# A change to a kernel

A Trainium2 kernel in raw Bass. Each change is traced through the code before it is run; then its result is given, and at the end why.

## The inputs

From the reference program:

~~~python
D_MODEL = 1024
BATCH = 1
SEQ = 1024
DEPTH = 2
DEC_BATCH = 1
DEC_SEQ = 32
PAST_LEN = 512
CHUNK = 64
QBLOCK = 128
HEAD_DIM = 64
ROPE_THETA = 10000.0
EPS = 1e-6
NEG = -1e30
A_HEADS = 4
A_KV_HEADS = 2
A_GROUP = A_HEADS // A_KV_HEADS
WINDOW = 128
B_HEADS = 4
B_SUB = HEAD_DIM // 2
C_HEADS = 4
C_NOPE = 64
C_ROPE = 32
C_QK = C_NOPE + C_ROPE
C_V = 64
C_Q_RANK = 256
C_KV_RANK = 128
M_HEADS = 4
N_MEM = 256
D_FF = 2816
CONV_W = 3
MIX_WIDTH = A_HEADS * HEAD_DIM + B_HEADS * HEAD_DIM + C_HEADS * C_V + M_HEADS * HEAD_DIM
IN_SIZES = (A_HEADS * HEAD_DIM, A_KV_HEADS * HEAD_DIM, A_KV_HEADS * HEAD_DIM,
            2 * B_HEADS * B_SUB, 2 * B_HEADS * B_SUB, B_HEADS * HEAD_DIM,
            C_Q_RANK, C_KV_RANK, C_ROPE, M_HEADS * HEAD_DIM)
IN_COLS = sum(IN_SIZES)
kernel_name = "hybrid_stream_encoder_step"
~~~

The reference program's inputs, by name, type and shape:

~~~text
x_prompt: float32 [1, 1024, 1024]
x_sample: float32 [1, 32, 1024]
cache_a_k: float32 [2, 1, 128, 2, 64]
cache_a_v: float32 [2, 1, 128, 2, 64]
cache_b_k: float32 [2, 1, 512, 8, 32]
cache_b_v: float32 [2, 1, 512, 4, 64]
cache_c_kv: float32 [2, 1, 512, 128]
cache_c_pe: float32 [2, 1, 512, 32]
cache_mem_k: float32 [2, 1, 256, 4, 64]
cache_mem_v: float32 [2, 1, 256, 4, 64]
state_conv: float32 [2, 1, 2, 5632]
mem_prompt: float32 [1, 256, 1024]
norm1_g: float32 [2, 1024]
w_in: float32 [2, 1024, 1952]
a_qn_g: float32 [2, 64]
a_kn_g: float32 [2, 64]
a_sinks: float32 [2, 4]
b_qn_g: float32 [2, 32]
b_kn_g: float32 [2, 32]
b_lambda: float32 [2, 4, 32]
b_subln_g: float32 [2, 64]
c_cq_g: float32 [2, 256]
c_ckv_g: float32 [2, 128]
c_wuq: float32 [2, 256, 384]
c_wukv: float32 [2, 128, 512]
c_qn_g: float32 [2, 96]
c_kn_g: float32 [2, 96]
m_norm_g: float32 [2, 1024]
m_wkv: float32 [2, 1024, 512]
m_qn_g: float32 [2, 64]
m_kn_g: float32 [2, 64]
w_o: float32 [2, 1024, 1024]
norm2_g: float32 [2, 1024]
f_win: float32 [2, 1024, 5632]
f_conv_w: float32 [2, 3, 5632]
f_conv_b: float32 [2, 5632]
f_wout: float32 [2, 2816, 1024]
~~~

## The kernel

This version passes the check below. Parts that the changes do not touch are left out, as marked.

~~~python
import concourse.bass as bass
from concourse import mybir
F32 = mybir.dt.float32
F32R = mybir.dt.float32r
ALU = mybir.AluOpType
ACT = mybir.ActivationFunctionType
AX = mybir.AxisListType
P = 128
DEPTH, D, SEQ, DEC, PAST = 2, 1024, 1024, 32, 512
KC = D // P
T = SEQ + DEC
PT_TILES = SEQ // P
# ... lines 13 to 20 left out
NMEM = 256
# ... lines 22 to 24 left out
def build_program(nc, I, O, consts):
    nc_alloc = nc.alloc_sbuf_tensor_at
    base0 = 16512
    R_C = base0
    R_H = R_C + 11520
    R_X = R_H + 2 * KC * T * 4
    R_Q = R_X + KC * T * 4
    R_V = R_Q + KC * T * 4
    R_W = R_V + 13 * 256 * 4
    R_END = 229344
    names = [0]
    class Region:
        def __init__(self, start, end):
            self.at, self.end = start, end
        def take(self, name, shape, dtype=F32):
            n = 4
            for s in shape[1:]:
                n *= s
            names[0] += 1
            t = nc_alloc(f"{name}_{names[0]}", list(shape), dtype, offset=self.at)
            self.at += (n + 31) // 32 * 32
            assert self.at <= self.end, (name, self.at - self.end)
            return t
# ... lines 48 to 50 left out
        def take(self, name, shape, dtype=F32):
            n = 4
            for s in shape[1:]:
                n *= s
            for r in self.regions:
                if r.at + (n + 31) // 32 * 32 <= r.end:
                    return r.take(name, shape, dtype)
            raise AssertionError(name)
# ... lines 59 to 93 left out
    R_W2 = R_W + 5120
    kb_s = Region(R_W + 24576, R_END).take("kb_s", [P, 8, PAST + DEC], F32R)
    kc_s = Region(R_W2, R_END).take("kc_s", [P, 8, PAST + DEC], F32R)
    ps = nc.alloc_psum_tensor("ps", [P, 8, 512], F32)
# ... lines 98 to 101 left out
    def sem(name):
        all_sems.append(nc.alloc_semaphore(name))
        return all_sems[-1]
    class S:
# ... lines 106 to 156 left out
        mem_squared = sem("mem_squared")
        mem_root = sem("mem_root")
        mem_scaled = sem("mem_scaled")
        mem_turned = sem("mem_turned")
        mem_copied = sem("mem_copied")
        lam_summed = sem("lam_summed")
# ... lines 163 to 168 stand in the diff
        up_copied = sem("up_copied")
        conv_init = sem("conv_init")
        conv_done = sem("conv_done")
        silu_done = sem("silu_done")
        prod_done = sem("prod_done")
        act_hi = sem("act_hi")
# ... lines 175 to 186 left out
    def chain(eng, sem):
        count = [0]
        def link(ins):
            count[0] += 1
            ins.then_inc(sem, 1)
            eng.wait_ge(sem, count[0])
# ... lines 193 to 195 left out
    def setup():
# ... lines 197 to 200 left out
        with nc.Block() as block:
# ... lines 202 to 208 left out
            def _(sp):
                sp.dma_start(x_in[:, 0:PT_TILES, :], I["x_prompt"][0].rearrange("(t p) d -> p t d", p=P)).then_inc(S.data_loaded0, 16)
                sp.dma_start(x_in[0:DEC, PT_TILES, :], I["x_sample"][0]).then_inc(S.data_loaded1, 16)
                sp.dma_start(rope[:, 0:PT_TILES, :], consts["rope"].rearrange("(t p) c -> p t c", p=P)).then_inc(S.small_loaded, 16)
                sp.dma_start(rope[0:DEC, PT_TILES, :], consts["rope"][PAST:PAST + DEC, :]).then_inc(S.small_loaded, 16)
# ... lines 214 to 228 left out
            def _(act):
                for n, (k, g) in enumerate(groups):
                    act.wait_ge(S.tr_done, n + 1)
                    c = 512 if g < 2 else DEC
                    act.copy(x_t[:, k, 512 * g:512 * g + c], ps[:, n % 4, 0:c]).then_inc(S.tr_copied, 1)
# ... lines 234 to 248 left out
    def add_squares(dve, sq, k=None):
        for k in range(KC) if k is None else [k]:
# ... lines 251 to 253 left out
            else:
                dve.wait_ge(S.x_sq, k)
                dve.tensor_tensor(sumsq[:, :], sumsq[:, :], sq[:, k % 2, :], ALU.add).then_inc(S.x_sq, 1)
    POOL_LO = (1, 3, 5)
    class Norm:
# ... lines 259 to 277 left out
        def high(self, act, k):
            act.wait_ge(S.norm_h, k + 1)
            act.copy(h_hi[:, k, :], self.h[:, k % 2, :]).then_inc(S.norm_hi, 1)
        def low(self, eng, k, sem):
            eng.wait_ge(S.norm_hi, k + 1)
            eng.wait_ge(S.norm_h, k + 1)
            eng.tensor_tensor(h_lo[:, k, :], self.h[:, k % 2, :], h_hi[:, k, :].bitcast(F32), ALU.subtract).then_inc(sem, 1)
        def scaled(self, dve):
            for k in range(KC + 1):
                if k < KC:
# ... lines 288 to 291 left out
                    dve.scalar_tensor_tensor(self.h[:, k % 2, :], x_t[:, k, :], cols[:, 0, g:g + 1], self.rinv[:, :],
                                             ALU.mult, ALU.mult).then_inc(S.norm_h, 1)
# ... lines 294 to 298 left out
        def wait_low(self, eng, k):
            if k in POOL_LO:
                eng.wait_ge(S.norm_lo_pool, POOL_LO.index(k) + 1)
            else:
                eng.wait_ge(S.norm_lo, sum(1 for q in range(k + 1) if q not in POOL_LO))
    class FirstNorm(Norm):
# ... lines 305 to 320 left out
        def sync(self, sp):
            layer, rows = self.layer, self.rows
            cw = I["f_conv_w"][layer].rearrange("j (c p) -> j c p", p=P)
            c2 = 2 * FC
            sp.dma_start(rows[2 * c2:2 * c2 + 8, 0, :], I["norm1_g"][layer].rearrange("(c p) -> c p", p=P)).then_inc(S.par_loaded, 16)
            sp.dma_start(rows[0:c2, 0, :], cw[0]).then_inc(S.par_loaded, 16)
            sp.dma_start(rows[c2:2 * c2, 0, :], cw[1]).then_inc(S.par_loaded, 16)
            sp.dma_start(rows[2 * c2 + 8:2 * c2 + 16, 0, :], I["norm2_g"][layer].rearrange("(c p) -> c p", p=P)).then_inc(S.par_loaded, 16)
            sp.dma_start(rows[2 * c2 + 16:2 * c2 + 24, 0, :], I["m_norm_g"][layer].rearrange("(c p) -> c p", p=P)).then_inc(S.par_loaded, 16)
            sp.dma_start(self.mem[:, :, :], I["mem_prompt"][0].rearrange("(t p) d -> p t d", p=P)).then_inc(S.mem_loaded, 16)
        def sync_rest(self, sp):
            layer, rows = self.layer, self.rows
# ... lines 333 to 348 left out
        def columns(self, pe, n):
            pe.wait_ge(S.par_loaded, 5 * 16) if n == 0 else pe.wait_ge(S.rest_loaded, 9 * 16)
            r = self.NROW[n]
            pe.transpose(ps[:, 4 + n, 0:r], self.rows[0:r, n, :], ident[0:r, 0:r]).then_inc(S.cols_turned, 1)
# ... lines 353 to 368 left out
        def scalar(self, act):
# ... lines 370 to 376 left out
            act.activation(self.mrt[:, :], self.mss[:, :], ACT.Sqrt, scale=1.0 / D, bias=eps_c[:, 0:1]).then_inc(S.mem_root, 1)
            act.wait_ge(S.cols_turned, 1)
            act.copy(cols[:, 0, 0:self.NROW[0]], ps[:, 4, 0:self.NROW[0]]).then_inc(S.cols_copied, 1)
# ... lines 380 to 388 left out
            for n in (1, 2):
                act.wait_ge(S.cols_turned, n + 1)
                act.copy(cols[:, n, 0:self.NROW[n]], ps[:, 4 + n, 0:self.NROW[n]]).then_inc(S.cols_copied, 1)
            act.wait_ge(S.lam_summed, 1)
            act.activation(self.lexp[:, :], self.lsum[:, :], ACT.Exp).then_inc(S.lam_exp, 1)
        def vector(self, dve):
# ... lines 395 to 398 left out
            for t in range(2):
                dve.tensor_scalar(self.mem[:, t, :], self.mem[:, t, :], self.mri[:, t:t + 1], None, ALU.mult).then_inc(S.mem_scaled, 1)
# ... lines 401 to 407 left out
            dve.tensor_reduce(self.lsum[:, :], self.lprod[:, :, :], AX.X, ALU.add).then_inc(S.lam_summed, 1)
# ... lines 409 to 446 left out
    def pieces_stage(layer, pieces, start, loads=(), late_loads=(), norm=None, order=None, over_results=None, results_size=0,
# ... lines 448 to 468 left out
        if any(p.rope_first for p in normed):
# ... lines 470 to 480 left out
        G = order or [(p, s) for p in pieces for s in range(len(p.steps))]
        NG = len(G)
        at = {(id(p), s): g for g, (p, s) in enumerate(G)}
# ... lines 484 to 549 left out
        def wait_bank(eng, x):
            g = max(q for q in range(NG) if tr_n[q] <= x and tr_n[q + 1] > x)
            if G[g][0].after:
                eng.wait_ge(S.tr_low, a_i[g] + 1)
            else:
                eng.wait_ge(S.tr_copied, x + 1)
# ... lines 556 to 569 left out
        def first_high(act, kk):
            act.wait_ge(w_sem[kk], 16)
            act.copy(w_hi[:, 2 * kk:2 * kk + 2, :], w_raw[:, 2 * kk:2 * kk + 2, :]).then_inc(S.hi_done, 1)
        def first_low(dve, kk):
            dve.wait_ge(S.hi_done, kk + 1)
            dve.tensor_tensor(w_lo[:, 2 * kk:2 * kk + 2, :], w_raw[:, 2 * kk:2 * kk + 2, :],
                              w_hi[:, 2 * kk:2 * kk + 2, :].bitcast(F32), ALU.subtract).then_inc(S.lo_done, 1)
        if True:
            def sync(sp):
# ... lines 579 to 589 left out
                for to, src in loads:
                    sp.dma_start(to, src).then_inc(S.loads_done, 16)
# ... lines 592 to 595 left out
                for g, (p, s) in enumerate(G):
                    t0, nt, r = p.steps[s]
                    if p in w_pieces and s == 0:
# ... lines 599 to 601 left out
                        elif late_loads:
                            sp.wait_ge(S.lo_done, 4 * len(w_pieces))
                            for to, src in late_loads:
                                sp.dma_start(to, src).then_inc(S.data_loaded0, 16)
                    if p.v_out:
# ... lines 607 to 609 left out
                        for to, src in outs:
                            sp.dma_start(to, src).then_inc(S.v_out, 16)
                            n_v += 16
                    if results_out(g):
                        sp.wait_ge(S.res_done, n_i[g] + 1)
                        for to, src in results_out(g):
                            sp.dma_start(to, src).then_inc(res_sem[n_i[g] % 2], 16)
# ... lines 617 to 627 left out
            if True:
                def multiply(pe, g):
# ... lines 630 to 642 left out
                    if p.placed:
                        q, qs = p.placed(s)
                        pe.wait_ge(S.tr_copied, tr_n[at[id(q), qs] + 1])
# ... lines 646 to 660 left out
            def tensor(pe):
# ... lines 662 to 698 left out
                for g in range(NG):
# ... lines 700 to 703 left out
                    if joint and g == 0:
                        pe.wait_ge(S.o_copied, joint["outs"])
                    turn(g)
            def scalar(act):
                def split(p):
                    n = w_pieces.index(p)
                    for kk in range(4):
                        act.wait_ge(w_sem[kk], 16 * (n + 1))
                        act.copy(w_hi[:, 2 * kk:2 * kk + 2, :], stage[:, kk, :, :]).then_inc(S.hi_done, 1)
# ... lines 713 to 716 left out
                def take(g):
                    p, s = G[g]
                    if not p.computed:
                        return
                    t0, nt, r = p.steps[s]
                    n = n_i[g]
                    act.wait_ge(S.z_done, z_i[g] + 1)
                    if p.normed and n >= 2:
                        act.wait_ge(S.res_done, n - 1)
                    if p.v_out is None and p.cached is None and s == 0 and p.w_col is None:
                        act.wait_ge(S.loads_done, n_loads)
                        if late_loads and g > first_of[id(w_pieces[-1])]:
                            act.wait_ge(S.data_loaded0, 16 * len(late_loads))
                    bank = ps[0:r, z_bank + z_i[g] % 2, 0:nt * p.zw].rearrange("p (t c) -> p t c", c=p.zw)
                    zv = zs[0:r, n % 2, 0:nt * p.zsw].rearrange("p (t c) -> p t c", c=p.zsw) if p.normed else None
                    for to, src in p.copies(t0, nt, r, bank, zv):
                        last = act.copy(to, src)
                    last.then_inc(S.z_copied, 1)
                    if g in split_after:
                        split(split_after[g])
                    if not p.normed:
                        return
                    act.wait_ge(S.z_copied, z_i[g] + 1)
                    if p.rope_first or p.shared is not None:
                        act.wait_ge(S.pre_rotated, rot_i[g] + 1)
                    if n >= 1:
                        act.wait_ge(S.ss_done, n)
                    act.activation(sq[0:r, 0:nt * p.n_el].rearrange("p (t c) -> p t c", c=p.n_el),
                                   zv[:, :, 0:p.n_el], ACT.Square).then_inc(S.sq_done, 1)
# ... lines 746 to 755 left out
                def place(g):
# ... lines 757 to 763 left out
                    for n, (j, b, m) in enumerate(turned(g)):
                        x = tr_n[g] + n
                        act.wait_ge(S.tr_done, x + 1)
                        if p.after:
# ... lines 768 to 774 left out
                            else:
                                act.copy(hi, src).then_inc(S.tr_copied, 1)
# ... lines 777 to 783 left out
                        to = dst[0:p.bw, b0 + b:b0 + b + m, c:c + r] if b0 is not None else dst[0:p.bw, c:c + r].unsqueeze(1)
                        act.copy(to, ps[0:p.bw, 4 + x % 4, 0:m * P].rearrange("p (m c) -> p m c", c=P)[:, :, 0:r]
                                 ).then_inc(S.tr_copied, 1)
                def high(g):
# ... lines 788 to 795 left out
                    act.copy(hi, src).then_inc(S.act_hi, 1)
# ... lines 797 to 812 left out
            def vector(dve):
# ... lines 814 to 816 left out
                def split(p):
                    n = w_pieces.index(p)
                    for kk in range(4):
                        dve.wait_ge(S.hi_done, 4 * n + kk + 1)
                        dve.tensor_tensor(w_lo[:, 2 * kk:2 * kk + 2, :], stage[:, kk, :, :],
                                          w_hi[:, 2 * kk:2 * kk + 2, :].bitcast(F32), ALU.subtract).then_inc(S.lo_done, 1)
# ... lines 823 to 825 left out
                for p in normed:
                    if p.scale is not None:
                        n = p.bw if p.late_gain else P
                        dve.tensor_scalar(p.gain_t[0:n, :], p.gain_t[0:n, :], p.scale, None, ALU.mult).then_inc(S.gain_scaled, 1)
# ... lines 830 to 854 left out
                def sum_squares(g):
# ... lines 856 to 865 left out
                    dve.tensor_reduce(ss[0:r, n % 2, 0:nt * p.H], sq[0:r, 0:nt * n_el].rearrange("p (g c) -> p g c", c=p.hd),
                                      AX.X, ALU.add).then_inc(S.ss_done, 1)
                def results(g):
# ... lines 869 to 886 left out
                    if p.late_gain:
                        dve.tensor_tensor(res[0:r, n % 2, 0:nt * n_el].rearrange("p (t h d) -> p t h d", t=nt, d=hd),
                                          zv[:, :, 0:n_el].rearrange("p t (h d) -> p t h d", d=hd),
                                          ri[0:r, 0:gh].rearrange("p (t h) -> p t h", t=nt).unsqueeze(3).broadcast_to([r, nt, H, hd]),
                                          ALU.mult).then_inc(S.res_done, 1)
# ... lines 892 to 908 left out
                def low(g):
# ... lines 910 to 918 left out
                    dve.tensor_tensor(lo, src, hi.bitcast(F32), ALU.subtract).then_inc(S.fin_done, 1)
                def low_turned(g):
# ... lines 921 to 928 left out
                    else:
                        dve.tensor_tensor(lo, src, hi.bitcast(F32), ALU.subtract).then_inc(S.tr_low, 1)
# ... lines 931 to 939 left out
            def gpsimd(pool):
# ... lines 941 to 944 left out
                for i, g in enumerate(steps):
                    p, s = G[g]
                    t0, nt, r = p.steps[s]
                    if p.shared is not None:
# ... lines 949 to 952 left out
                        else:
                            q, qs = producer
                            pool.wait_ge(S.res_done, n_i[at[id(q), qs]] + 1)
# ... lines 956 to 970 left out
                    pool.tensor_tensor(a[:, :, 16:32], x2, cos, ALU.mult)
                    pool.tensor_tensor(b[:, :, 0:16], x2, nsin, ALU.mult)
                    pool.tensor_tensor(b[:, :, 16:32], x1, sin, ALU.mult).then_inc(S.pool_step, 1)
                    pool.wait_ge(S.pool_step, turned_steps)
                    pool.tensor_tensor(z[:, :, p.hd - 32:p.hd], a, b, ALU.add).then_inc(S.pre_rotated, 1)
        return Stage(sync=sync, tensor=tensor, scalar=scalar, vector=vector, gpsimd=gpsimd,
                     hooks=dict(weights=first_weights, gains=first_gains, high=first_high, low=first_low, multiply=multiply))
    PAIRS = [(2 * i, 2, P) for i in range(4)] + [(PT_TILES, 1, DEC)]
    SINGLES = [(t, 1, P) for t in range(PT_TILES)] + [(PT_TILES, 1, DEC)]
    def zs_copy(t0, nt, r, bank, zs):
        return [(zs, bank)]
    def frames(p_out, s_out, layer, pat="h d"):
        def f(t0, nt):
            if t0 < PT_TILES:
                return p_out[layer, 0, t0 * P:(t0 + nt) * P].rearrange(f"(t p) {pat} -> p t ({pat})", p=P) if pat != "c" else \
                    p_out[layer, 0, t0 * P:(t0 + nt) * P].rearrange("(t p) c -> p t c", p=P)
            o = s_out[layer, 0]
# ... lines 988 to 996 stand in the diff
        es = w.take("es", [P, 2, 4])
        rden = w.take("rden", [P, 4, 4])
        osb = w.take("osb", [P, 4, 2 * P])
        one_head = tok is not None
        NJ = len(jobs)
        pv_jobs = [j for j in range(NJ) if not diff or j % 2 == 1]
        NPV = len(pv_jobs)
        def segs(j):
            jb = jobs[j]
            out = []
            for i in range(len(jb["heads"])):
                c = 0
                while c < jb["keys"]:
                    n = min(P, jb["keys"] - c)
                    out.append((i, jb["tile0"] + c // P, i * 256 + c, n))
                    c += n
            return out
        def turn_groups(j):
            out, cur = [], []
            for n, sg in enumerate(segs(j)):
                if cur and (len(cur) == 4 or segs(j)[cur[0]][3] != sg[3]):
                    out.append(cur)
                    cur = []
                cur.append(n)
            out.append(cur)
            return out
        first_group = [0]
        for j in pv_jobs:
            first_group.append(first_group[-1] + len(turn_groups(j)))
        def n_out(p):
            return len(jobs[pv_jobs[p]]["out"])
        def take_out(eng, p):
            r = jobs[pv_jobs[p]]["rows"]
            t, h = p // 4, p % 4
            eng.wait_ge(S.pv_done, p + 1)
            if h == 0 and t >= 4:
                eng.wait_ge(o_sem[t % 4], 16 * (t // 4))
# ... lines 1034 to 1039 stand in the diff
        def short(j):
            return len(jobs[j]["heads"]) == 1 and jobs[j]["keys"] <= 512
        def banks(j):
            return [j % 4] if short(j) else [2 * (j % 2), 2 * (j % 2) + 1]
        def before(j):
            return max([i + 1 for i in range(j) if set(banks(i)) & set(banks(j))], default=0)
        def upto(j, far):
            last = min(j + far, NJ - 1)
            if last + 1 < NJ and all(short(i) for i in range(j, last + 2)):
# ... lines 1049 to 1052 left out
        else:
            sent = [16 * sum(n_out(x) for x in range(q, NPV, 4)) for q in range(4)]
        if True:
            def tensor(pe):
                def scores(j):
                    jb = jobs[j]
                    r, q0, k0, kn = jb["rows"], jb["q_col"], jb["k_col"], jb["keys"]
                    if before(j):
                        pe.wait_ge(S.exp_done, before(j))
                    for a, tiles in enumerate(jb["paired"]):
                        for m, (qt, kt) in enumerate(tiles):
                            for half in range(2):
                                rows = slice(64 * half, 64 * half + 64)
                                last = pe.matmul(ps[0:r, banks(j)[half], a * 256:a * 256 + kn], qt[rows, a, q0:q0 + r],
                                                 kt[rows, jb["k_blk"](a), k0:k0 + kn], start=(m == 0), stop=(m == len(tiles) - 1))
                    for i, h in enumerate([] if jb["paired"] else jb["heads"]):
                        for c in range(0, kn, 512):
                            n = min(512, kn - c)
                            col = i * 256 + c
                            out = ps[0:r, banks(j)[0] + col // 512, col % 512:col % 512 + n]
                            pairs = products(h)
                            for m, (qb, kb) in enumerate(pairs):
                                last = pe.matmul(out, q_st[0:nk, qb, q0:q0 + r], jb["k"][0:nk, jb["k_blk"] + kb, k0 + c:k0 + c + n],
                                                 start=(m == 0), stop=(m == len(pairs) - 1))
                    last.then_inc(S.s_done, 1)
                def turn(p):
                    j = pv_jobs[p]
                    r = jobs[j]["rows"]
                    if one_head and not diff:
                        pe.wait_ge(S.exp_done, j + 1)
                    else:
                        pe.wait_ge(S.p_ready, p + 1)
                    sg = segs(j)
# ... lines 1086 to 1092 stand in the diff
                                                ident[0:r, 0:r])
                        last.then_inc(S.pt_done, 1)
# ... lines 1095 to 1104 stand in the diff
                            last = pe.matmul(ps[0:r, 6 + p % 2, 0:64], pt[0:kn, p % 2, n, 0:r],
                                             v_of(kt)[0:kn, 64 * vh:64 * vh + 64], start=(n == 0), stop=(n == len(sg) - 1))
                        last.then_inc(S.pv_done, 1)
                        return
                    v_heads = jobs[j]["v_heads"]
                    for two in range(2):
                        its = [i for i, hp in enumerate(v_heads) if hp[0] // 2 == two]
                        its.sort(key=lambda i: v_heads[i][0])
                        mine = [[n for n, x in enumerate(sg) if x[0] == i] for i in its]
                        for m in range(len(mine[0])):
                            for i, blocks in zip(its, mine):
                                _, kt, _, kn = sg[blocks[m]]
                                hp = v_heads[i]
                                part = 64 * (hp[0] % 2)
                                last = pe.matmul(ps[part:part + 64, 6 + p % 2, two * P:two * P + r],
                                                 v_of(kt)[0:kn, 64 * hp[1]:64 * hp[1] + 64], pt[0:kn, p % 2, blocks[m], 0:r],
                                                 start=(m == 0), stop=(m == len(blocks) - 1))
                    last.then_inc(S.pv_done, 1)
                issued = 0
                p = 0
                for j in range(NJ + 1):
# ... lines 1126 to 1128 left out
                    if p < NPV and pv_jobs[p] == j - 1:
                        if nxt and p == NPV - 1:
                            pe.wait_ge(S.exp_done, NJ - 1)
# ... lines 1132 to 1139 left out
            def vector(dve):
# ... lines 1141 to 1143 left out
                def maximum(j):
                    jb = jobs[j]
                    r, kn, nh = jb["rows"], jb["keys"], len(jb["heads"])
# ... lines 1147 to 1155 left out
                    if sinks:
                        link(dve.tensor_reduce(mx[0:r, 0:nh], v, AX.X, ALU.max, negate=True))
                        link(dve.tensor_tensor(nm[0:r, j % 4, 0:nh], mx[0:r, 0:nh], negsink[0:r, :], ALU.min))
                        dve.tensor_tensor(es[0:r, j % 2, :], sink[0:r, :], nm[0:r, j % 4, 0:nh], ALU.add).then_inc(S.nm_done, 1)
                    else:
                        dve.tensor_reduce(nm[0:r, j % 4, 0:nh], v, AX.X, ALU.max, negate=True).then_inc(S.nm_done, 1)
                def divide(j):
                    jb = jobs[j]
                    r, kn, nh = jb["rows"], jb["keys"], len(jb["heads"])
# ... lines 1165 to 1167 left out
                    if sinks:
                        link(dve.tensor_tensor(rsum[0:r, j % 4, 0:nh], rsum[0:r, j % 4, 0:nh], es[0:r, j % 2, :], ALU.add))
# ... lines 1170 to 1174 left out
                    if not diff:
                        if j >= 4:
                            dve.wait_ge(S.o_copied, j - 3)
                        dve.reciprocal(rden[0:r, j % 4, 0:1], rsum[0:r, j % 4, 0:1]).then_inc(S.den_ready, 1)
                        dve.wait_ge(S.den_ready, j + 1)
                        return
                    q = j // 2
                    first, second = prob[0:r, (j - 1) % 4, 0:kn], prob[0:r, j % 4, 0:kn]
                    if q >= 4:
                        dve.wait_ge(S.o_copied, q - 3)
                    link(dve.reciprocal(rden[0:r, q % 4, 0:2].unsqueeze(2), rsum[0:r, (j - 1) % 4:(j - 1) % 4 + 2, 0:1]))
# ... lines 1186 to 1191 stand in the diff
                    if one_head:
                        take_out(dve, p)
                        return
                    jb = jobs[pv_jobs[p]]
                    r = jb["rows"]
                    dve.wait_ge(S.pv_done, p + 1)
                    if p >= 4:
                        dve.wait_ge(o_sem[p % 4], 16 * sum(n_out(x) for x in range(p % 4, p, 4)))
                    dve.tensor_copy(osb[:, p % 4, :].rearrange("p (h c) -> p h c", c=P)[:, :, 0:r],
                                    ps[:, 6 + p % 2, 0:2 * P].rearrange("p (h c) -> p h c", c=P)[:, :, 0:r]
                                    ).then_inc(S.o_copied, 1)
                seen = 0
                p = 0
                for j in range(NJ):
                    while seen <= upto(j, 1):
# ... lines 1207 to 1218 stand in the diff
                for j in range(NJ):
                    r, kn, nh = jobs[j]["rows"], jobs[j]["keys"], len(jobs[j]["heads"])
                    if nh > 1:
                        pool.wait_ge(S.den_ready, j + 1)
                        v = prob[0:r, j % 4, :].rearrange("p (h c) -> p h c", c=256)[:, :, 0:kn]
                        pool.tensor_tensor(v, v, rden[0:r, j % 2, 0:nh].unsqueeze(2).broadcast_to([r, nh, kn]),
                                           ALU.mult).then_inc(S.p_ready, 1)
            def scalar(act):
                def exponent(j):
                    jb = jobs[j]
                    r, kn, nh = jb["rows"], jb["keys"], len(jb["heads"])
                    act.wait_ge(S.nm_done, j + 1)
                    if j >= 4:
                        if diff and j % 2 == 0:
                            act.wait_ge(S.p_ready, (j - 4) // 2 + 1)
                        else:
                            act.wait_ge(S.pt_done, first_group[sum(1 for q in pv_jobs if q <= j - 4)])
                        if one_head and not diff:
                            act.wait_ge(S.den_ready, j - 3)
                    for i in range(nh):
                        col = i * 256
                        src = ps[0:r, banks(j)[0]:banks(j)[-1] + 1, :].rearrange("p a b -> p (a b)")[:, col:col + kn]
                        last = act.activation(prob[0:r, j % 4, col:col + kn], src, ACT.Exp, bias=nm[0:r, j % 4, i:i + 1],
# ... lines 1242 to 1245 left out
                def turned_copy(p):
                    j = pv_jobs[p]
                    r = jobs[j]["rows"]
                    sg = segs(j)
                    if p >= 2:
                        act.wait_ge(S.pv_done, p - 1)
                    for n, grp in enumerate(turn_groups(j)):
                        g = first_group[p] + n
                        act.wait_ge(S.pt_done, g + 1)
                        kn = sg[grp[0]][3]
# ... lines 1256 to 1264 stand in the diff
                        nxt.hooks["high"](act, j - at)
                    if p < NPV and pv_jobs[p] == j - 1:
                        turned_copy(p)
                        if diff and p >= 2:
                            take_out(act, p - 2)
                        p += 1
# ... lines 1271 to 1273 left out
            def sync(sp):
                if nxt:
                    nxt.hooks["gains"](sp)
                    if one_head:
                        sp.wait_ge(S.s_done, 8)
                    nxt.hooks["weights"](sp)
                if one_head:
                    for n, t in enumerate(tiles):
                        r = tile_rows(t)
                        sp.wait_ge(S.o_copied, 4 * n + 4)
                        sp.dma_start(o_tok_dram[t * P:t * P + r, tok:tok + 256], osb[0:r, n % 4, :]).then_inc(o_sem[n % 4], 16)
                    return
                for p in range(NPV):
                    jb = jobs[pv_jobs[p]]
                    sp.wait_ge(S.o_copied, p + 1)
# ... lines 1289 to 1344 left out
    def single_jobs(n_heads, v_head, k_s, tiles=range(TILES)):
        out = []
        for t in tiles:
            for h in range(n_heads):
                prompt = t < PT_TILES
                r = tile_rows(t)
                kn = (t + 1) * P if prompt else PAST + DEC
# ... lines 1352 to 1355 left out
    def quad_jobs(feat0, kind):
        out = []
        kh, kl = (ak_hi, ak_lo) if kind == "a" else (mk_hi, mk_lo)
        for t in range(TILES):
# ... lines 1360 to 1362 left out
            if kind == "a":
                if prompt:
                    tile0, kn = max(t - 1, 0), P if t == 0 else 2 * P
                    masks = [(lower, kn - 64, kn)] + ([(upper, 0, 64)] if t else [])
                    k_col = tile0 * P
                else:
                    tile0, kn, k_col = PT_TILES, P + DEC, SEQ
                v_heads = [(h, h // 2) for h in range(4)]
            else:
                tile0, kn, k_col = (0 if prompt else 2), NMEM, (0 if prompt else NMEM)
# ... lines 1373 to 1407 left out
    def pieces_b(layer):
# ... lines 1409 to 1411 left out
        def v_tiles(t0, nt):
# ... lines 1413 to 1416 left out
        bq = piece(PAIRS, w_col=COL["bq"], copies=zs_copy, zsw=256, H=8, hd=32, rope_half=16, gain=I["b_qn_g"][layer],
                   scale=32 ** -0.5, stack="hlhl", to=lambda t: (q_st, 0, t * P))
# ... lines 1419 to 1435 left out
    def pieces_a(layer):
        room = Regions(Region(R_W, R_W + 16384), Region(R_W + 20992, R_W + 24064), Region(R_W + 40960, R_VAM))
        kc = Region(R_W + 24064, R_W + 24576).take("kc", [P, P])
        def v_tiles(t0, nt):
# ... lines 1440 to 1474 left out
    def pieces_c(layer):
# ... lines 1476 to 1491 left out
        q_up = piece(SINGLES, product=q_product, placed=lambda s: (cq, s // 2), zw=384, zsw=384, copies=zs_copy, H=4, hd=96,
                     rope_first=True, gain=I["c_qn_g"][layer], scale=96 ** -0.5, stack="after96",
                     late_gain=True,
                     to=lambda t: (q_st[:, 0::2, :], q_st[:, 1::2, :], t * P))
# ... lines 1496 to 1499 left out
        def keys(steps, latents, shared, v_tile, placed, to):
# ... lines 1501 to 1509 left out
        pieces = [
# ... lines 1511 to 1514 left out
            keys([(t, 1, P) for t in range(4)] + [(4, 1, DEC)],
                 lambda t, r: ckv_s[:, t * P:t * P + r] if t < 4 else ckv_t[:, SEQ:T],
                 lambda s: (cpe_s[:, s, :], True, None) if s < 4 else (cpe_all[0:DEC, PT_TILES, :], False, (ckv, 4)),
# ... lines 1518 to 1523 left out
        order += [(p, s) for p in pieces[3:] for s in range(len(p.steps))]
        return pieces_stage(layer, pieces, R_W2, order=order, joint=FOUR_HEADS,
            loads=[(w_uq[:, :, :], I["c_wuq"][layer].rearrange("(k p) n -> p k n", p=P))],
            late_loads=[(w_ukv[:, :], I["c_wukv"][layer]),
                        (lat_in[:, :, :], I["cache_c_kv"][layer, 0].rearrange("(t p) c -> p t c", p=P)),
                        (cpe_s[:, :, :], I["cache_c_pe"][layer, 0].rearrange("(t p) c -> p t c", p=P))])
# ... lines 1530 to 1536 stand in the diff
                last = pe.matmul(ps[:, s0 + b, 0:BAND], lh, rh_[:, b * BAND:(b + 1) * BAND],
                                 start=(first_k and n == 0), stop=(last_k and n == 2))
        return last
    def w_o_block(layer):
        o_in = Region(R_Q, R_V).take("o_in", [P, 4, T])
        w = Region(R_Q + 16 * T, R_V)
# ... lines 1543 to 1547 left out
        w = Region(R_W, R_END)
# ... lines 1549 to 1559 left out
        def unit_columns(u):
            k, part = units[u]
            n = 512 if part < 2 else DEC
            return k, slice(512 * part, 512 * part + n), ps[:, 6 + u % 2, 0:n]
        with nc.Block() as block:
            @block.sync
            def _(sp):
# ... lines 1567 to 1574 left out
                def load_tokens(c, sem):
                    sp.dma_start(o_tok[:, 0:PT_TILES, c:c + 256],
                                 o_tok_dram[0:SEQ, c:c + 256].rearrange("(t p) c -> p t c", p=P)).then_inc(sem, 16)
                    sp.dma_start(o_tok[0:DEC, PT_TILES, c:c + 256], o_tok_dram[SEQ:T, c:c + 256]).then_inc(sem, 16)
# ... lines 1579 to 1590 left out
            def _(act):
                def split_w(m):
# ... lines 1593 to 1595 left out
                    act.copy(w_hi[:, m % 3, :, :], stage[:, m % 2, :, :]).then_inc(S.act_hi, 1)
                def high(i):
                    act.wait_ge(f_sem[i], 16)
                    act.copy(h_hi[:, by_feature[i], :], o_in[:, i, :]).then_inc(S.hi_done, 1)
                def unit_high(u):
# ... lines 1601 to 1604 left out
                    else:
                        act.copy(h_hi[:, k, c], src).then_inc(S.tr_copied, 1)
# ... lines 1607 to 1612 left out
                for rows, tiles in b_parts:
                    act.activation(b_sq[rows, tiles, :], o_tok[rows, tiles, 0:256], ACT.Square).then_inc(S.sq_done, 1)
                high(3)
                act.wait_ge(S.ss_done, 3)
                act.activation(b_rt[:, :, :], b_ss[:, :, :], ACT.Sqrt, scale=1.0 / HD, bias=eps_c[:, 0:1]).then_inc(S.rt_done, 1)
# ... lines 1618 to 1630 left out
            def _(dve):
                def split_w(m):
                    dve.wait_ge(S.act_hi, m + 1)
                    dve.tensor_tensor(w_lo[:, m % 3, :, :], stage[:, m % 2, :, :], w_hi[:, m % 3, :, :].bitcast(F32),
                                      ALU.subtract).then_inc(S.act_lo, 1)
                def low(i):
                    k = by_feature[i]
                    dve.wait_ge(S.hi_done, i + 1)
                    dve.tensor_tensor(h_lo[:, k, :], o_in[:, i, :], h_hi[:, k, :].bitcast(F32), ALU.subtract).then_inc(S.lo_done, 1)
                def unit_low(u):
                    k, c, src = unit_columns(u)
                    dve.wait_ge(S.tr_copied, u + 1)
                    if k < 4:
                        dve.scalar_tensor_tensor(h_lo[:, k, c], src, subln_c[:, 0:1], h_hi[:, k, c].bitcast(F32),
                                                 ALU.mult, ALU.subtract).then_inc(S.tr_low, 1)
                    else:
                        dve.tensor_tensor(h_lo[:, k, c], src, h_hi[:, k, c].bitcast(F32), ALU.subtract).then_inc(S.tr_low, 1)
# ... lines 1648 to 1654 left out
                for n, (rows, tiles) in enumerate(b_parts):
                    dve.wait_ge(S.sq_done, n + 1)
                    dve.tensor_reduce(b_ss[rows, tiles, :], b_sq[rows, tiles, :].rearrange("p t (h c) -> p t h c", c=HD),
                                      AX.X, ALU.add).then_inc(S.ss_done, 1)
# ... lines 1659 to 1662 left out
                for rows, tiles in b_parts:
# ... lines 1664 to 1666 left out
                    dve.tensor_tensor(v, v, b_ri[rows, tiles, :].unsqueeze(3).broadcast_to([n, nt, 4, HD]),
                                      ALU.mult).then_inc(S.h_ready, 1)
# ... lines 1669 to 1674 left out
                def add_sq(m):
                    dve.wait_ge(S.x_ready, m + 1)
                    if m:
                        dve.wait_ge(S.x_sq, m)
                        dve.tensor_tensor(sumsq[:, :], sumsq[:, :], sq[:, m % 2, :], ALU.add).then_inc(S.x_sq, 1)
                    else:
                        dve.tensor_copy(sumsq[:, :], sq[:, 0, :]).then_inc(S.x_sq, 1)
                for m in range(KC):
# ... lines 1683 to 1687 left out
                    dve.tensor_tensor(xm, ps[:, s0:s0 + 3, 0:BAND], xm, ALU.add).then_inc(S.x_added, 1)
# ... lines 1689 to 1692 left out
            def _(pe):
# ... lines 1694 to 1696 left out
                def turn_unit(u):
                    k, part = units[u]
                    if k < 4:
                        pe.wait_ge(S.h_ready, part + 1)
# ... lines 1701 to 1736 left out
    def ffn_block(layer):
# ... lines 1738 to 1773 left out
        def ahead(i, j, eng_split):
# ... lines 1775 to 1778 left out
            elif not (isinstance(i, int) and i == FG):
                nxt = i + 1
# ... lines 1781 to 1784 left out
        with nc.Block() as block:
            @block.sync
            def _(sp):
                def load(i, j):
                    n, _, sg = number(i, j)
# ... lines 1790 to 1797 left out
                    sp.dma_start(dst, src).then_inc(w_sem[sg], 16)
# ... lines 1799 to 1893 left out
            def _(act):
                act.wait_ge(S.pool_step, 1)
                def split(i, j):
                    n, ws, sg = number(i, j)
                    act.wait_ge(w_sem[sg], 16 * (n // 2 + 1) if isinstance(n, int) else 8 * (n - (j % 2)) + 16)
# ... lines 1899 to 1919 left out
                    act.copy(w_hi[:, ws, :], stage[:, sg, :]).then_inc(S.hi_done, 1)
# ... lines 1921 to 1937 left out
                def high(i, par, j):
# ... lines 1939 to 1942 left out
                    act.copy(act_hi[:, par, q, :], prod[:, :]).then_inc(S.act_hi, 1)
# ... lines 1944 to 1986 left out
            def _(dve):
                def split(i, j):
                    n, ws, sg = number(i, j)
# ... lines 1990 to 2024 left out
                def add(i, m):
# ... lines 2026 to 2164 left out
~~~

## The check

Each version is built for the chip and then run in the instruction-level simulator with its race detector on. The run must end, and the outputs must be finite and agree with the reference within bounds. A version can fail by a data race, a semaphore race, a deadlock, NaN or inf, wrong values, a read of memory that it has not written, or a refusal by the build. The simulator fills memory that was never written with NaN and refuses most reads of bytes that still belong to an earlier tile.

## Change 1, to the kernel above

~~~diff
--- before.py
+++ after.py
@@ -163,6 +163,10 @@
         lam_exp = sem("lam_exp")
         pt_done = sem("pt_done")
         pt_copied = sem("pt_copied")
+        pt_low = sem("pt_low")
+        v_high = sem("v_high")
+        v_low = sem("v_low")
+        out_part = sem("out_part")
         pv_done = sem("pv_done")
         o_copied = sem("o_copied")
         up_done = sem("up_done")
@@ -988,9 +992,20 @@
             return (o.rearrange(f"p {pat} -> p ({pat})") if pat != "c" else o).unsqueeze(1)
         return f
     def attention_stage(jobs, v_of, products, nk, w, prob_at=None, pt_at=None, sinks=False, diff=False, tok=None, tiles=range(TILES),
-                        nxt=None, at=3):
+                        nxt=None, at=3, pair=None):
         prob = (prob_at or w).take("prob", [P, 4, 1024])
-        pt = (pt_at or w).take("pt", [P, 2, 9, P])
+        pt = (pt_at or w).take("pt", [P, 2, 9, P], F32R if pair else F32)
+        if pair:
+            pt_lo = pair.take("pt_lo", [P, 2, 9, P], F32R)
+            v_pair = pair.take("v_pair", [P, 13, 4, P], F32R)
+            part = pair.take("part", [P, 64])
+            v_tiles = []
+            for jb in jobs:
+                own = [jb["tile0"] + c for c in range((jb["keys"] + P - 1) // P)]
+                v_tiles.append([kt for kt in own if not any(kt in x for x in v_tiles)])
+            v_sum = [sum(len(x) for x in v_tiles[:j]) for j in range(len(jobs) + 1)]
+        def v_rows(kt):
+            return DEC if kt == 12 else P
         mx = w.take("mx", [P, 4])
         nm = w.take("nm", [P, 4, 4])
         rsum = w.take("rsum", [P, 4, 4])
@@ -1034,6 +1049,10 @@
             to, src, scale = osb[0:r, t % 4, 64 * h:64 * h + 64], ps[0:r, 6 + p % 2, 0:64], rden[0:r, p % 4, 0:1]
             if diff:
                 eng.mul(to, src, scale).then_inc(S.o_copied, 1)
+            elif pair:
+                eng.tensor_scalar(part[0:r, :], ps[0:r, 6 + p % 2, 64:P], scale, None, ALU.mult).then_inc(S.out_part, 1)
+                eng.wait_ge(S.out_part, p + 1)
+                eng.scalar_tensor_tensor(to, src, scale, part[0:r, :], ALU.mult, ALU.add).then_inc(S.o_copied, 1)
             else:
                 eng.tensor_scalar(to, src, scale, None, ALU.mult).then_inc(S.o_copied, 1)
         o_sem = (S.out0, S.out1, S.out2, S.out3)
@@ -1086,7 +1105,7 @@
                     for n, grp in enumerate(turn_groups(j)):
                         g = first_group[p] + n
                         if g >= 2:
-                            pe.wait_ge(S.pt_copied, g - 1)
+                            pe.wait_ge(S.pt_low if pair else S.pt_copied, g - 1)
                         for i, b in enumerate(grp):
                             _, _, col, kn = sg[b]
                             last = pe.transpose(ps[0:kn, 4 + g % 2, i * P:i * P + r], prob[0:r, j % 4, col:col + kn],
@@ -1095,10 +1114,20 @@
                 def values(p):
                     j = pv_jobs[p]
                     r = jobs[j]["rows"]
-                    pe.wait_ge(S.pt_copied, first_group[p + 1])
+                    pe.wait_ge(S.pt_low if pair else S.pt_copied, first_group[p + 1])
                     if p >= 2:
                         pe.wait_ge(S.o_copied, p - 1)
                     sg = segs(j)
+                    if pair:
+                        pe.wait_ge(S.v_low, v_sum[j + 1])
+                        vh = jobs[j]["v_head"]
+                        both, high = ps[0:r, 6 + p % 2, 0:P], ps[0:r, 6 + p % 2, 0:64]
+                        for n, (_, kt, _, kn) in enumerate(sg):
+                            pe.matmul(both, pt[0:kn, p % 2, n, 0:r], v_pair[0:kn, kt, vh, :], start=(n == 0), stop=False)
+                            last = pe.matmul(high, pt_lo[0:kn, p % 2, n, 0:r], v_pair[0:kn, kt, vh, 0:64],
+                                             start=False, stop=(n == len(sg) - 1))
+                        last.then_inc(S.pv_done, 1)
+                        return
                     if one_head:
                         for n, (_, kt, _, kn) in enumerate(sg):
                             vh = jobs[j]["v_head"]
@@ -1186,6 +1215,23 @@
                     link(dve.scalar_tensor_tensor(rden[0:r, q % 4, 2:3], rden[0:r, q % 4, 1:2], neglam[0:r, :],
                                                   rsum[0:r, (j - 1) % 4, 0:1], ALU.mult, ALU.mult))
                     dve.scalar_tensor_tensor(second, second, rden[0:r, q % 4, 2:3], first, ALU.mult, ALU.add).then_inc(S.p_ready, 1)
+                def low_values(j):
+                    for n, kt in enumerate(v_tiles[j]):
+                        k = v_rows(kt)
+                        dve.wait_ge(S.v_high, v_sum[j] + n + 1)
+                        dve.tensor_tensor(v_pair[0:k, kt, :, 64:P], v_of(kt)[0:k, :].rearrange("p (h c) -> p h c", c=64),
+                                          v_pair[0:k, kt, :, 0:64].bitcast(F32), ALU.subtract).then_inc(S.v_low, 1)
+                def turned_low(p):
+                    r = jobs[p]["rows"]
+                    sg = segs(p)
+                    for n, grp in enumerate(turn_groups(p)):
+                        g = first_group[p] + n
+                        dve.wait_ge(S.pt_copied, g + 1)
+                        kn = sg[grp[0]][3]
+                        own = slice(grp[0], grp[0] + len(grp))
+                        dve.tensor_tensor(pt_lo[0:kn, p % 2, own, 0:r],
+                                          ps[0:kn, 4 + g % 2, 0:len(grp) * P].rearrange("p (m c) -> p m c", c=P)[:, :, 0:r],
+                                          pt[0:kn, p % 2, own, 0:r].bitcast(F32), ALU.subtract).then_inc(S.pt_low, 1)
                 def out_copy(p):
                     if diff:
                         return
@@ -1207,12 +1253,18 @@
                         maximum(seen)
                         seen += 1
                     divide(j)
+                    if pair:
+                        low_values(j)
+                        if j >= 1:
+                            turned_low(j - 1)
                     if p < NPV and pv_jobs[p] == j:
                         p += 1
                         if p >= 4:
                             out_copy(p - 4)
                     if nxt and 0 <= j - at < 4:
                         nxt.hooks["low"](dve, j - at)
+                if pair:
+                    turned_low(NJ - 1)
                 for q in range(max(0, NPV - 3), NPV):
                     out_copy(q)
             def gpsimd(pool):
@@ -1256,9 +1308,15 @@
                         act.copy(pt[0:kn, p % 2, grp[0]:grp[0] + len(grp), 0:r],
                                  ps[0:kn, 4 + g % 2, 0:len(grp) * P].rearrange("p (m c) -> p m c", c=P)[:, :, 0:r]
                                  ).then_inc(S.pt_copied, 1)
+                def high_values(j):
+                    for kt in v_tiles[j]:
+                        k = v_rows(kt)
+                        act.copy(v_pair[0:k, kt, :, 0:64], v_of(kt)[0:k, :].rearrange("p (h c) -> p h c", c=64)).then_inc(S.v_high, 1)
                 exponent(0)
                 p = 0
                 for j in range(NJ + 1):
+                    if pair and j < NJ:
+                        high_values(j)
                     if j + 1 < NJ:
                         exponent(j + 1)
                     if nxt and 0 <= j - at < 4:
@@ -1530,7 +1588,7 @@
     def attention_c():
         return attention_stage(single_jobs(4, lambda h: h, kc_s), lambda kt: v_big[:, kt, :],
                                lambda h: [(2 * h, 2 * h), (2 * h, 2 * h + 1), (2 * h + 1, 2 * h)], 96,
-                               Region(R_W2 + 17408, R_END), tok=256)
+                               Region(R_W2 + 17408, R_END), tok=256, pair=Region(R_H, R_X))
     def dense(pe, wh, wl, kidx, first_k, last_k, rhs_hi, rhs_lo, s0):
         for n, (lh, rh_) in enumerate(((wh, rhs_hi), (wh, rhs_lo), (wl, rhs_hi))):
             for b in range(BANDS):
~~~

### Trace

1. Hunks in order.
- H1: new semaphores `pt_low`, `v_high`, `v_low`, `out_part`.
- H2: argument `pair`. `pt` becomes F32R. New `pt_lo` [P,2,9,P] F32R, `v_pair` [P,13,4,P] F32R, `part` [P,64]; lists `v_tiles`, `v_sum`; `v_rows`.
- H3: `take_out` writes `part` from bank `6 + p % 2` columns 64:128, waits on `out_part`, then writes `osb`.
- H4: `turn` waits on `pt_low` for banks 4/5.
- H5: `values` waits on `pt_low` and `v_low`; two F32R matmuls per key block into bank `6 + p % 2`.
- H6: DVE `low_values`, `turned_low`.
- H7: their calls in the DVE loop.
- H8: ACT `high_values`.
- H9: `attention_c` passes `pair=Region(R_H, R_X)`.

2. Setting. `attention_c` has `one_head` true and `diff` false. With 9 tiles x 4 heads, NJ = NPV = 36 and p = j. Keys are (t+1)·128 for prompt tiles and 544 for the sample tile. Turn groups per job: 1 for t = 0..3, 2 for t = 4..7, 2 for the sample (4 blocks of 128, then one of 32). So `first_group` = 0,1,..,16,18,20,..,56.

3. Space. R_H holds 2·8·1056·4 = 67584 bytes. The new tiles need 9216 + 26624 + 256 = 36096, which fits. Is h still live there? The region is sized for `h_hi`/`h_lo`. In `w_o_block`, `high` and `unit_high` write `h_hi` again. The lines that order attention c after the last projection reading h are left out, as is the semaphore allocation limit and clearing (`all_sems` registers the new four through `sem`).

4. `v_tiles`. For j = 4t it is [t], since earlier tiles are taken; other prompt jobs get []. The sample job's `tile0` is left out. R_V holds 13 tiles and `v_rows` treats 12 as the short one, which matches tiles 8..12 at j = 32. `v_sum` = 0,1,1,1,1,2,..; `v_sum[33]` = 13. `values(0)` waits for `v_low` ≥ 1 and `values(32)` for ≥ 13. All four heads are written in one copy per tile. For kt = 12 rows 0:32 are written, and `segs` gives kn = 544 − 512 = 32, so only written rows are read. `low_values` waits `v_high ≥ v_sum[j] + n + 1`, the n-th copy of `high_values(j)`. Each `v_pair` tile is written once, so no reuse hazard arises. `values` gets the high half transitively through `v_low`.

5. Banks 4/5. ACT copy g and DVE low g both read bank `4 + g % 2`. The Trainium skill, PSUM — Partial Sum Buffer, warns that even two readers on one bank and quadrant collide. `dve.wait_ge(S.pt_copied, g + 1)` puts DVE after ACT. The next PE write, group g+2, waits `pt_low ≥ g+1`, the low of group g. ACT's copy g+2 waits `pt_done ≥ g+3`, so it follows too. The chain PE, ACT, DVE, PE is closed.

6. `pt` and `pt_lo` slot reuse. ACT's `turned_copy(p)` overwrites slot p%2 after `pv_done ≥ p − 1`, which is `values(p−2)`, the PE reader. The new DVE reader `turned_low(p−2)` precedes `values(p−2)` by `pe.wait_ge(S.pt_low, first_group[p + 1])`. DVE's write of `pt_lo` slot p%2 has no direct wait on `pv_done`, but it waits on `pt_copied` of a copy issued after ACT's `pv_done` wait. Ordered transitively. `pt_lo` is written on the same kn, blocks and r that the matmul reads.

7. Deadlock in the DVE order? DVE trip j: maximum up to `upto(j,1)`, `divide(j)`, `low_values(j)`, `turned_low(j−1)`, `out_copy(j−3)` (p is j+1 after the increment).
- `turned_low(j−1)` needs PE `turn(j−1)` and ACT `turned_copy(j−1)`, which needs `values(j−3)`.
- `values(j−3)` needs `turned_low(j−3)` (trip j−2) and `o_copied ≥ j−4`, that is `out_copy(j−5)` (trip j−2). Both are earlier.
- `turn(j−1)`, first group g = `first_group[j−1]`, needs the low of g−2, which belongs to job j−2 or j−3, done by trip j−1. The second group needs the low of g−1, last group of job j−2, trip j−1.
- `out_copy(j−3)` needs `values(j−3)`, met as above.

8. The remaining risk is PE order: DVE trip j begins with maxima needing scores ahead, before `turned_low(j−1)`. PE must issue those scores before it blocks on `values(j−1)`. The PE loop lines 1126–1139 and the tail of `upto` are partly left out. In the visible form scores are issued at the head of PE trip j', then work for job j'−1. The passing code constrains it: `values(p)` waits for `out_copy(p−2)`, issued in DVE trip p+1 after that trip's maxima. The new need, `turned_low(p)`, is also in trip p+1, just before `out_copy(p−2)`. So for p ≥ 2 `values(p)` is gated by no later DVE trip than before. `turn(p)` needs trip ≤ p only, while the previous `values` call on PE already needed trip p−1 or p; if PE runs `turn(p)` before `values(p−1)`, trip p maxima need scores up to `upto(p,1)`, issued no later than the head of PE trip p+1. No cycle shows in the printed lines.

9. ACT side. `turned_copy(j−1)` sits in ACT trip j after `exponent(j+1)`, which needs `nm_done ≥ j+2`, issued at the head of DVE trip j, before `turned_low(j−1)`. Its waits on `den_ready ≥ j−2` and `pt_done` are older. `high_values(j)` has no wait and comes first. Last trip: `turned_low(35)` follows the loop, then `out_copy(33..35)`. `values(35)` needs `o_copied ≥ 34`, `out_copy(33)`, which needs `values(33)`, satisfied. `divide(j)` waits `o_copied ≥ j−3`, `out_copy(j−4)` in trip j−1.

10. Accumulation. Only the first `both` matmul has `start=True`. By the same PSUM page it clears the bits of the bank and sets them on columns 0:128. The `high` matmuls add on columns 0:64. Columns 0:64 hold hi·hi + lo·hi, 64:128 hold hi·lo; only lo·lo is dropped, the same three products as `dense`. The `stop` flag falls on the 0:64 matmul only; the page says the last flag has no effect. Both operands are F32R, contiguous, starting at partition 0, widths 128 and 64, r = 128 or 32.

11. `take_out`. Each new instruction has one PSUM tensor input; `scale` is an SBUF pointer scalar. The read of `part` waits on `out_part ≥ p+1`. Suspicion: `part` is single-buffered, so call p+1 overwrites it while call p's `scalar_tensor_tensor` reads it. In the loop, between `out_copy(j−3)` and `out_copy(j−2)` stands `divide(j+1)` with `dve.wait_ge(S.o_copied, j − 2)`, exactly that instruction's completion, for j+1 ≥ 4. First case: `out_copy(0)` in trip 3, `divide(4)` waits `o_copied ≥ 1`. Closed in the loop.

12. The tail. `out_copy(32)` runs in trip 35, then `turned_low(35)`, then `out_copy(33)`, 34, 35 back to back, with no `divide`. `out_copy(34)` waits `pv_done ≥ 35`. `values(34)` waited `o_copied ≥ 33`, covering only `out_copy(32)`. Its write of `part` is thus not ordered by semaphore after the read in `out_copy(33)` (`o_copied` 34). `out_copy(35)`: `values(35)` covers 33, not the read in 34. This is a write after read on one engine. The Trainium skill, VectorE: DVE Perf Modes, states that read-after-write on DVE needs a semaphore, and does not say so for write-after-read; DVE's queue is strict FIFO. The passing code nevertheless guards such cases (`divide` waits on `o_copied` before rewriting `rden`, read by DVE itself), which shows the same pattern being treated as a hazard here.

13. Weighing. Space, counts, banks, accumulation and progress close on printed lines. One access stays open: the write of `part` in `out_copy(34)` and `out_copy(35)` against the preceding read, with no wait on any schedule. The forecast is a data race on `part` at the end of the first attention c stage; a pass follows if same-engine write-after-read is accepted as ordered.

Verdict before the run: it fails with a data race (chance of passing: 42 in 100).

### Result

The version failed with a data race.

~~~text
RaceCondition: Single-core race (core 0)
WRITE(part_151_8393) without proper synchronization with prior op READ(part_151_8393) which is DVE instruction #1021, but this WRITE is only synchronized with DVE instructions through #1020.
Prior Instruction I-10192 : DVE TensorScalarPtr wait:S[out_part]>=33 out=[dt.float32@osb_157_8399_set:[[1024, 32], [1, 64]]] in=[dt.float32@ps_set+3072:[[4096, 32], [1, 64]], dt.float32@rden_156_8398_set:[[16, 32], [1, 1]], dt.float32@part_151_8393_set:[[64, 32], [1, 64]]] op0=AluOpType.mult reverse0=False op1=AluOpType.add reverse1=False apply_transpose=False is_tensor_scalar_addr=False is_scalar_tensor_tensor=True is_tensor_tensor_scan=False negate_second_output=False  update:S[o_copied]++1
Current Instruction I-10198 : DVE TensorScalarPtr wait:S[pv_done]>=34 out=[dt.float32@part_151_8393_set:[[64, 32], [1, 64]]] in=[dt.float32@ps_set+3648:[[4096, 32], [1, 64]], dt.float32@rden_156_8398_set+4:[[16, 32], [1, 1]]] op0=AluOpType.mult reverse0=False op1=AluOpType.bypass reverse1=False apply_transpose=False is_tensor_scalar_addr=False is_scalar_tensor_tensor=False is_tensor_tensor_scan=False negate_second_output=False  update:S[out_part]++1
~~~

## Trying a fix

Step 12 found the unguarded tail rewrite of `part`. In the message, `out_part` >= 33 marks the read in `out_copy(32)`, and `pv_done` >= 34 marks the write in `out_copy(33)`, one call earlier than the step names. The write needs `o_copied` >= p.

~~~diff
--- before.py
+++ after.py
@@ -1051,4 +1051,6 @@
                 eng.mul(to, src, scale).then_inc(S.o_copied, 1)
             elif pair:
+                if p:
+                    eng.wait_ge(S.o_copied, p)
                 eng.tensor_scalar(part[0:r, :], ps[0:r, 6 + p % 2, 64:P], scale, None, ALU.mult).then_inc(S.out_part, 1)
                 eng.wait_ge(S.out_part, p + 1)
~~~

Before call p writes `part`, p calls have each raised `o_copied` once on DVE, so the new wait covers the read in call p - 1, in the loop and in the tail. It depends only on earlier DVE instructions, so it adds no cycle and takes no space. The remaining risk is a second fault after this stage, such as a live tile in `R_H` or values out of bounds. Neither shows in printed lines, so a pass is likely. Chance of passing: 90 in 100.

The patched version passed the check.

The pass confirms that ordering each write of `part` after the previous read closes the race; the patched version was not run on a chip. The patch cures the fault. Inside the loop `divide` already waits for the same count, so order is added only in `out_copy(33)`, `out_copy(34)` and `out_copy(35)`, whose writes can no longer overlap the previous read. Two slots of `part`, picked by `p % 2`, would likely also do, through the `o_copied` wait in `values` (not run).

## Why change 1 failed

The rule comes from the message: for the race detector, a DVE write after a DVE read of the same bytes needs a semaphore path or an explicit drain between the two, and queue order does not count.

Before the change `take_out` had no scratch buffer to rewrite. In the loop, `divide` with `dve.wait_ge(S.o_copied, j - 3)` happens to give that path; after trip 35 no `divide` follows.

Harm on a chip is unsettled. The Trainium skill, VectorE: DVE Perf Modes, reports stale data for a same-engine read after write, which is another order of accesses.

The trace in hindsight. Steps 11 and 12 decided it: single-buffered `part`, covered by `divide` in the loop, uncovered in the tail.

Step 13 is false in "One access stays open: the write of `part` in `out_copy(34)` and `out_copy(35)`". Three writes are open, and the first is in `out_copy(33)`. Step 12 listed that call but never tested it: `values(33)` waits only for `o_copied` ≥ 32, which covers `out_copy(31)`. The patched version also closes 34 and 35.

The failing run settles step 13's doubt: the detector does not accept DVE queue order for a write after read. Steps 3, 4 and 8 rested on left-out lines; the patched version keeps those lines and passes in the simulator.

To carry over. When a change adds a single scratch buffer that one engine writes and then reads on every call, check each rewrite for a semaphore path from the previous read. Where a wait in the loop body gives that cover, test the calls after the loop too, starting with the first one against the last call inside the loop.
